# A change to a kernel

A Trainium2 kernel in Tile. Each change is traced through the code before it is run; then its result is given, and at the end why.

## The inputs

From the reference program:

~~~python
D_MODEL = 1024
BATCH = 1
SEQ = 256
DEPTH = 2
GRID_W = 64
CTX_LEN = 256
EPS = 1e-6
POOL_WINDOWS = (2, 4, 8, 16)
POOL_GROUPS = 4
POOL_GROUP_DIM = D_MODEL // 16
POOL_WIDTH = POOL_GROUPS * POOL_GROUP_DIM
SGU_CHUNK = 128
SGU_HEADS = 4
SGU_HEAD_DIM = D_MODEL // 16
SGU_WIDTH = SGU_HEADS * SGU_HEAD_DIM
NA_HEAD_DIM = 64
NA_HEADS = D_MODEL // 128
NA_WIDTH = NA_HEADS * NA_HEAD_DIM
NA_KH = 8
NA_KW = 16
ROPE_THETA = 10000.0
N_BRANCH = 3
D_FF = 4 * D_MODEL
P_END = POOL_WIDTH
U_END = P_END + SGU_WIDTH
VS_END = U_END + SGU_WIDTH
Q_END = VS_END + NA_WIDTH
K_END = Q_END + NA_WIDTH
V_END = K_END + NA_WIDTH
PROJ_COLS = V_END + N_BRANCH * D_MODEL
SPLIT_POINTS = (P_END, U_END, VS_END, Q_END, K_END, V_END)
N_MIXERS = 3
D_FF_2 = 4 * D_MODEL
NORM_EPS = 1e-6
ROPE_BASE = 10000.0
A_HEADS = 8
A_DQK = D_MODEL // (2 * A_HEADS)
A_DV = D_MODEL // A_HEADS
A_CHUNK = 128
A_IN = 2 * A_HEADS * A_DQK + A_HEADS * A_DV + D_MODEL + 4 * A_HEADS
SWA_HEADS = 16
def setup_inputs(seed=0):
    out = dict(first_inputs(seed))
    for name, value in second_inputs(seed + 1).items():
        if name != "x":
            out[name + "_2"] = value
    return out
def setup_inputs(seed=0):
    import zlib
    import numpy as np
    out = dict(_drawn_inputs(seed))
    spreads = {}
    factors = {'na_rpb': 7.042,
     'norm_mix_2': 6.592,
     'norm_ffn_2': 4.599,
     'mlstm_head_norm_2': 8.0,
     'swa_sink_2': 8.0,
     'final_norm_2': 2.797}
    for name, (base, spread) in spreads.items():
        noise = np.random.default_rng([zlib.crc32(name.encode()), seed]).standard_normal(out[name].shape)
        drawn = base * np.exp(spread * noise) if base else spread * noise
        out[name] = jnp.asarray(drawn.astype(out[name].dtype))
    for name, factor in factors.items():
        out[name] = (out[name] * factor).astype(out[name].dtype)
    return out
~~~

## The kernel

This version passes the check below. Parts that the changes do not touch are left out, as marked.

~~~python
from contextlib import contextmanager, nullcontext
from itertools import cycle
import numpy as np
import ml_dtypes
import concourse.bacc as bacc
import concourse.bass as bass
import concourse.tile as tile
from concourse import mybir
from concourse.bass_utils import run_bass_kernel_spmd
F32 = mybir.dt.float32
F32R = mybir.dt.float32r
BF16 = mybir.dt.bfloat16
# ... lines 13 to 15 left out
P = 128
D = 1024
KT = 8
T = 512
L = 256
# ... lines 21 to 24 left out
CTX, LAT = 0, 1
# ... lines 26 to 38 left out
        for _ in range(self.at.count(self.n)):
# ... lines 40 to 42 left out
        for _ in self.parts:
            pass
class Builder:
    def __init__(self, tc, io, stack):
        self.tc, self.nc, self.io = tc, tc.nc, io
# ... lines 48 to 50 left out
        self.ready, self.late = [], []
# ... lines 52 to 55 left out
        self.cp = pool("consts", bufs=1)
# ... lines 57 to 64 left out
    def t(self, tag, shape=(P, T), dt=F32):
        return self.xp.tile(list(shape), dt, tag=tag, bufs=self.SLOTS[tag], name=self.name(tag))
    def T1(self, shape=(P, L)):
        return self.t("T1", shape)
    def sm(self, n, s="sm"):
        return self.xp.tile([P, n], F32, tag="sm", bufs=24, name=self.name(s))
    def ps(self, tag, shape=(P, T), s=None):
        bufs = {"mm": 2, "mx": 1, "S": 2, "T": 2, "acc": 1}[tag]
        return self.pp.tile(list(shape), F32, tag=tag, bufs=bufs, name=self.name(s or tag))
# ... lines 74 to 78 left out
    def act(self, out, in_, func=AF.Copy, **kw):
        return self.nc.scalar.activation(out, in_, func, **kw)
    def stt(self, out, a, scalar, b, op0, op1):
        return self.nc.vector.scalar_tensor_tensor(out, a, scalar, b, op0, op1)
    def mm(self, out, lhsT, rhs, start=True, stop=True, **kw):
        return self.nc.tensor.matmul(out, lhsT=lhsT, rhs=rhs, start=start, stop=stop, **kw)
    def tr(self, out, in_):
        k = in_.shape[0]
        return self.nc.tensor.transpose(out, in_, self.ident[:k, :k])
# ... lines 88 to 115 left out
    def rows_of(self, pss, tiles, ks_of, xs, r0, r1, a, e, steps=None, strict=False):
# ... lines 117 to 137 left out
    def group(self, tiles, ks_of, xs, cols, evac, steps=None):
# ... lines 139 to 149 left out
    def gemm(self, aps, xs, c0, evac, head=0, tail=0, order=(LAT, CTX), pre=None, mid=None, flush=True):
        kt, n = len(xs), len(aps)
        by_stream = [(L, T)] if c0 else [(s * L, (s + 1) * L) for s in order]
        ks_of = lambda d: range(kt)
        i = 0
        while i < n - tail:
            m = max(head, 1) if i == 0 else 1
            cols = by_stream if m > 1 and not self.ready else [(c0, T)]
            tiles = [(i + j, self.ready.pop(0) if self.ready else self.wload(aps[i + j], kt))
                     for j in range(m)]
            steps = Steps(pre, PRE) if pre and i == 0 else None
            self.group(tiles, ks_of, xs, cols[:1], evac, steps)
            if steps:
                steps.finish()
            for ae in cols[1:]:
                for tile in tiles:
                    self.group([tile], ks_of, xs, [ae], evac)
            if m == 1:
                self.drip()
            i += m
        if flush:
            self.flush()
        if tail:
            tiles = [(i + j, self.wload(aps[i + j], kt)) for j in range(tail)]
            self.last_tiles(tiles, ks_of, xs, by_stream, evac, mid)
    def flush(self):
        late, self.late = self.late, []
        for part in late:
            part()
    def last_tiles(self, tiles, ks_of, xs, by_stream, evac, mid):
        steps = Steps(mid, MID) if mid else None
        for s, cols in enumerate(by_stream):
            for tile in tiles:
                self.group([tile], ks_of, xs, [cols], evac, steps if s else None)
        if steps:
            steps.finish()
    def gemm2(self, aps, xs, c0, evac, tail=0, mid=None):
        n = len(aps)
        for i in range(n - tail):
            w = self.wload(aps[i], 8)
            for j in range(2):
                self.group([(2 * i + j, w)], lambda d: range(4 * (d % 2), 4 * (d % 2) + 4),
                           xs, [(c0, T)], evac)
            self.drip()
        if tail:
            tiles = [(2 * i + j, w) for i, w in
                     [(i, self.wload(aps[i], 8)) for i in range(n - tail, n)] for j in range(2)]
            by_stream = [(L, T)] if c0 else [(L, T), (0, L)]
            self.last_tiles(tiles, lambda d: range(4 * (d % 2), 4 * (d % 2) + 4), xs,
                            by_stream, evac, mid)
    def gemm_rows(self, aps, n, xs, banks, evac, between=None, c0=0):
        pss = [self.ps(tag)[:, :n] for tag in banks]
        m = 8 // len(aps)
        for i, ap in enumerate(aps):
            wh, wl = self.ready.pop(0) if self.ready else self.wload(ap, m * n // P)
            for c, ps in enumerate(pss, c0 // P):
                for j in range(m):
                    k = i * m + j
                    xh, xl = (x[:, c * P:(c + 1) * P] for x in xs[k])
                    rh, rl = (x[:, j * n:(j + 1) * n] for x in (wh, wl))
                    self.mm(ps, xh, rh, start=(k == 0), stop=False)
                    self.mm(ps, xh, rl, start=False, stop=False)
                    self.mm(ps, xl, rh, start=False, stop=(k == KT - 1))
                if k == KT - 1:
                    with self.sooner(SOONER):
                        evac(c, ps)
            self.flush()
            if between and 2 * (i + 1) == len(aps):
                between()
            self.drip()
    def load(self, pool, name, shape=None, dt=F32, tag=None):
        src = self.io[name]
# ... lines 222 to 224 left out
    def consts(self):
        nc, cp = self.nc, self.cp
        cs = [self.load(cp, f"c{b}") for b in range(2)]
        self.silu = [cp.tile([P, KT, 2], F32, name=f"silu{b}") for b in range(2)]
        for c, t in zip(cs, self.silu):
            self.act(t, c, AF.Tanh, scale=0.5)
            self.stt(t, t, 1.0, c, ALU.add, ALU.mult)
            nc.vector.tensor_scalar_mul(t, t, 0.5)
        self.ct0 = cp.tile([P, KT, 32], F32, name="ct0")
        nc.vector.memset(self.ct0, 0.0)
        nc.vector.tensor_copy(self.ct0[:, :, 0:2], self.silu[0])
        self.h = cp.tile([P, KT, T], F32, name="h")
        self.sums = cp.tile([P, T], F32, name="sums")
        self.sq_last = {}
        self.ones = cp.tile([P, P], F32, name="ones")
        nc.vector.memset(self.ones, 1.0)
        self.mean = cp.tile([P, 1], F32, name="mean")
        nc.vector.memset(self.mean, 1.0 / D)
# ... lines 243 to 252 stand in the diff
        xs = self.new_xs("A")
        A = cp.tile([P, KT, 2], F32, name="A0_0")
        R = {}
        def squares():
            for s in (LAT, CTX):
                for k in range(KT):
                    self.square(k, s * L, (s + 1) * L, adder=nc.vector)
        def rstd(r, s):
            pr = self.rows(r)
            R[s] = self.T1()
            self.act(R[s], pr)
        def products(half):
            ps = sums[half] = self.ps("acc", (P, L))
            for k in range(KT):
                src = self.io["wfirst"][half, k]
                if half and k < 4:
                    raw = self.t("Y", (P, 2, 512))
                    nc.sync.dma_start(raw, src)
                    raw = [raw[:, i] for i in range(2)]
                else:
                    raw = [self.t("Q" if half else "B") for _ in range(2)]
                    for i in range(2):
                        nc.sync.dma_start(raw[i], src[:, i])
                for g in range(4):
                    ins = self.mm(ps[32 * g:32 * g + 32, :], self.ct0[:, k, :],
                                  raw[g // 2][:, g % 2 * L:g % 2 * L + L],
                                  start=(k == 0), stop=(k == KT - 1))
                if half == 0 and k == 4:
                    with self.tc.issue_after(ins.ins):
                        rs[CTX] = self.variance(CTX)
                        rstd(rs[LAT], LAT)
                if half == 0 and k == KT - 1:
                    with self.tc.issue_after(ins.ins):
                        rstd(rs[CTX], CTX)
                if half and k in (5, 7):
                    second.append(self.wload(ws[1, len(second)], 8, nc.gpsimd))
                yield ins
            if half:
                columns = self.mod_out(0, (0, 1), 4 * half, ps)
                yield
                yield columns()
        def modulated(ks):
            self.norm_scale(0, 0, A, ks)
            for k in ks:
                for s in (LAT, CTX):
                    self.modulate(xs, s, A, self.mod[0][:, 0], R[s], (k,))
# ... lines 299 to 301 left out
        for s, src in ((LAT, "xT"), (CTX, "ctxT")):
            nc.sync.dma_start(self.h[:, :, s * L:(s + 1) * L], self.io[src])
        self.ident = self.load(cp, "ident")
        self.vec = [self.load(cp, "vec0")]
        squares()
        rs[LAT] = self.variance(LAT)
        self.whole(products(0))
        columns = self.mod_out(0, (0, 1), 0, sums[0])
# ... lines 310 to 312 left out
        first.append(self.wload(ws[0, 1], 8))
        modulated(range(1, 4))
        pss = [self.ps(tag) for tag in ("mm", "mm", "mx", "S")]
# ... lines 316 to 321 left out
        def finish(evac):
            self.rows_of(pss, tiles(second), ks_of, xs, 4, KT, 0, T)
            self.take(pss, tiles(second), 0, T, evac)
            self.drip()
        self.vec += [self.load(cp, f"vec{i}") for i in range(1, 4)]
        self.fin = self.load(cp, "fin")
        return xs, finish
    def mod_out(self, i, cgs, f0, ps):
        n = len(cgs)
        rows = self.T1((P, n, P))
        self.act(rows.rearrange("p a b -> p (a b)"), ps)
        def columns():
            pt = self.ps("T", (P, n, P))
            for j, cg in enumerate(cgs):
                ins = self.tr(pt[:, j, :], rows[:, j, :])
                src = pt[:, j, :].rearrange("p (g c) -> p g c", g=4)[:, :, 0:2]
                bias = self.vec[i][:, 16 + cg * 8 + f0:16 + cg * 8 + f0 + 4]
                self.nc.vector.tensor_add(self.mod[i][:, cg, f0:f0 + 4], src,
                                          bias.unsqueeze(2).to_broadcast([P, 4, 2]))
            return ins
        return columns
    def mod_units(self, i, groups):
        w, sc = self.io[f"wmod{i}"], self.silu[i // 2]
        def unit(cg, half, k):
            raw = self.staged(w[cg, k][:, half * 512:half * 512 + 512], 512, cycle(["mraw"]))
            a0, a1 = self.macc[:, 0], self.macc[:, 1]
            alone = i % 2 == 1 and cg >= 2
            if not alone or k % 2 == 0:
                s = LAT if alone else CTX
                if k == 0:
                    self.nc.vector.tensor_scalar_mul(a0, raw, sc[:, k, s:s + 1])
                else:
                    self.stt(a0, raw, sc[:, k, s:s + 1], a0, ALU.mult, ALU.add)
            if not alone or k % 2:
                if k < 2 - (not alone):
                    self.act(a1, raw, scale=sc[:, k, LAT:LAT + 1])
                else:
                    self.act(raw, raw, scale=sc[:, k, LAT:LAT + 1])
# ... lines 360 to 375 stand in the diff
                out += [((i, cg), (lambda cg=cg, half=half, k=k: unit(cg, half, k)))
                        for k in range(KT)]
        return out
    def drip(self):
        self.owed += self.rate
        while self.owed >= 1 and self.pending:
            self.owed -= 1
            self.one()
        self.owed = min(self.owed, 1.0)
    def one(self):
        self.pending.pop(0)[1]()
    def need(self, i, cg):
        while any(key == (i, cg) for key, _ in self.pending):
            self.one()
        self.flush()
    def scales(self, i, which):
        self.need(i, 3 * which)
        self.need(i, 1 + 3 * which)
        a = self.cp.tile([P, KT, 2], F32, name=f"A{i}_{which}")
        self.norm_scale(i, which, a, range(KT))
        return a, self.mod[i][:, 3 * which]
    def norm_scale(self, i, which, a, ks):
        k0, k1 = ks[0], ks[-1] + 1
        g = self.vec[i][:, 8 * which + k0:8 * which + k1].unsqueeze(2)
        self.stt(a[:, k0:k1], self.mod[i][:, 1 + 3 * which, k0:k1], 1.0,
                 g.to_broadcast([P, k1 - k0, 2]), ALU.add, ALU.mult)
    def square(self, k, c0, c1, slot=None, adder=None, **kw):
        slot = c0 // L if slot is None else slot
        sums = self.sums[:, slot * L:(slot + 1) * L]
        sq = sums if k == 0 else self.T1()
# ... lines 406 to 412 left out
    def variance(self, s):
        ps = self.ps("T", (P, 2))
        self.mean_square(ps, s)
        v, r = self.sm(2), self.sm(2)
        self.nc.vector.tensor_scalar(v, ps, EPS, None, ALU.add)
        self.nc.gpsimd.tensor_tensor(r, v, self.m05[:, :2], ALU.pow)
        return r
    def mean_square(self, ps, slot):
        parts = [self.sums[:, slot * L:(slot + 1) * L], self.sq_last.pop(slot)]
        for j in range(2):
            for i, part in enumerate(parts):
                self.mm(ps[:, j:j + 1], part[:, j * P:(j + 1) * P], self.mean,
                        start=(i == 0), stop=(i == 1))
    def rows(self, r):
        n = r.shape[1]
        pr = self.ps("T", (P, n * P))
        for j in range(n):
            self.mm(pr[:, j * P:(j + 1) * P], r[:, j:j + 1].to_broadcast([P, P]), self.ident)
        return pr
    def norm_twice(self, xs, A, S):
        ps = self.ps("T", (P, 4))
        self.mean_square(ps[:, 0:2], LAT)
        self.mean_square(ps[:, 2:4], CTX)
        v, r = self.sm(4), self.sm(4)
        self.nc.vector.tensor_scalar(v[:, 0:2], ps[:, 0:2], EPS, None, ALU.add)
        self.stt(v[:, 2:4], v[:, 0:2], EPS, ps[:, 2:4], ALU.mult, ALU.add)
# ... lines 439 to 441 left out
        R = self.T1()
# ... lines 443 to 449 left out
    def plain_xs(self, A, S):
        xs = []
# ... lines 452 to 456 left out
        def scale(k):
# ... lines 458 to 462 left out
    def norm(self, xs, s, A, S, keep=None):
        v = self.variance(s)
        yield
        R = self.rows(v)
        if s == CTX or keep is not None:
            pr, R = R, self.T1()
            self.act(R, pr)
        if keep is not None:
            keep.append(R)
        self.modulate(xs, s, A, S, R, range(KT))
    def whole(self, parts):
        for _ in parts:
            pass
    def modulate(self, xs, s, A, S, R, ks):
        c0, c1 = s * L, (s + 1) * L
# ... lines 478 to 484 left out
    def new_xs(self, tag, n=KT):
        return [(self.t(tag, dt=F32R), self.t(tag, dt=F32R)) for _ in range(n)]
    def add_to_h(self, g, squares=True, gain=None, then=None):
        def evac(d, ps, c0, c1):
            for s in range(2):
                a, b = max(c0, s * L), min(c1, (s + 1) * L)
                if a < b:
                    hv = self.h[:, d, a:b]
                    self.stt(hv, ps[:, a - c0:b - c0], g[:, d, s:s + 1], hv, ALU.mult, ALU.add)
                    if squares:
                        self.square(d, a, b)
                        if gain is not None:
                            self.square(d, a, b, CTX, scale=gain[:, d:d + 1])
                    if then:
                        then(d)
        return evac
    def mlp(self, i, xs, c0, tag, pre=None, mid=None, before_last=None, gain=None, plain=None):
# ... lines 502 to 506 left out
        def up(q, **kw):
            hs = []
            def evac(j, ps, a, b, bias=0.0):
                n = b - a
                r = self.t("Q")[:, :n]
                self.act(r, ps, AF.Relu, bias=bias)
                sq = self.t("Q")[:, :n]
                self.nc.vector.tensor_mul(sq, r, r)
                if j == len(hs):
                    hs.extend(self.new_xs(tag, 1))
                hi, lo = hs[j]
                self.act(hi[:, a:b], r, AF.Square)
                self.nc.vector.tensor_sub(lo[:, a:b], sq, hi[:, a:b].bitcast(F32))
            aps = [w1[4 * q + j] for j in range(4)]
# ... lines 521 to 540 left out
        up(0, head=3, pre=pre)
# ... lines 542 to 549 left out
        down(7, tail=3, mid=mid)
    def rope(self, dst, src, perm, tab):
        ps = self.ps("T", (P, L))
        self.mm(ps, perm, src)
        t1, t2 = self.T1(), self.T1()
        self.nc.gpsimd.tensor_mul(t1, src, tab[:, 0, :])
        self.nc.vector.tensor_mul(t2, ps, tab[:, 1, :])
        self.nc.vector.tensor_add(dst, t1, t2)
    def to_tokens(self, src, dst, c0):
        n = (T - c0) // P
        pt = self.ps("T", (P, 4, P))
# ... lines 561 to 564 left out
    def put_k(self, kh, kl, c, src):
        for hh in range(2):
            r, o = HALF[hh], HALF[1 - hh]
            self.act(kh[hh][r, c], src[r])
            self.act(kh[hh][o, c], src[r])
            self.nc.vector.tensor_sub(kl[r, c], src[r], kh[hh][r, c].bitcast(F32))
    def put_q(self, q, c, src, scale=1.0):
        for hh in range(2):
            r, o = HALF[hh], HALF[1 - hh]
            self.act(q[r, hh, c], src[r], scale=scale)
            self.stt(q[o, hh, c], src[r], scale, q[r, hh, c].bitcast(F32), ALU.mult, ALU.subtract)
# ... lines 576 to 579 left out
    def attend_lat(self, S, bias, sink=None):
        nc = self.nc
        mx, den = self.sm(4), self.sm(3)
        nc.vector.reduce_max(mx[:, 0:1], S[:, :L], axis=AX.X)
        nc.vector.tensor_tensor_reduce(S[:, L:], S[:, L:], bias, 1.0, mx[:, 0:1],
                                       ALU.add, ALU.max, mx[:, 1:2])
        if sink is None:
            nc.vector.tensor_scalar_mul(mx[:, 2:3], mx[:, 1:2], -1.0)
        else:
            nc.vector.tensor_scalar(mx[:, 2:3], mx[:, 1:2], sink, -1.0, ALU.max, ALU.mult)
        e = self.t("E")
        self.act(e, S, AF.Exp, bias=mx[:, 2:3], accum_out=den[:, 0:1])
        if sink is not None:
            self.act(den[:, 1:2], sink, AF.Exp, bias=mx[:, 2:3])
# ... lines 594 to 596 left out
        pt = self.ps("T", (P, 4, P))
        for b in range(4):
            self.tr(pt[:, b, :], e[:, b * P:(b + 1) * P])
        pT = self.t("W", (P, 4, P))
        self.act(pT, pt)
        return pT
    def attend_ctx(self, q, kh, kl, hh):
        nc = self.nc
        S = self.ps("S", (P, 2, L))
        for qt in range(2):
            self.score(S[:, qt, :], q, slice(qt * P, (qt + 1) * P), kh, kl, hh)
        mx, den = self.sm(4), self.sm(4)
        nc.vector.reduce_max(mx[:, 0:2], S, axis=AX.X)
        nc.vector.tensor_scalar_mul(mx[:, 2:4], mx[:, 0:2], -1.0)
        e = self.t("E")
        for qt in range(2):
            self.act(e[:, qt * L:(qt + 1) * L], S[:, qt, :], AF.Exp, bias=mx[:, 2 + qt:3 + qt],
# ... lines 614 to 619 left out
        pt = self.ps("T", (P, 2, 2, P))
        for qt in range(2):
            for b in range(2):
                self.tr(pt[:, qt, b, :], pn[:, qt, b * P:(b + 1) * P])
        pT = self.t("W", (P, 4, P))
        self.act(pT, pt.rearrange("p a b c -> p (a b) c"))
        return [pT[:, 0:2, :], pT[:, 2:4, :]]
    def weigh(self, o, qt, pts, v, vcols):
        nb = pts[0].shape[1]
        for b in range(nb):
            for hh in range(2):
                self.mm(o[64 * hh:64 * hh + 64, qt, :], v[b][:, vcols[hh]:vcols[hh] + 64],
# ... lines 632 to 635 left out
def block1(b, ph, l, xs, pre, after):
    nc, io = b.nc, b.io
    c0 = 0 if l == 0 else L
    segs = 2 if l == 0 else 1
    swT = b.load(ph, f"swT{l}", tag="swT")
    sgb = b.load(ph, f"sgb{l}", tag="sgb")
    wpl = b.load(ph, f"wpl{l}", tag="wpl")
    if l == 0:
        b.rope1 = b.load(ph, "rope1")
        b.perm1 = b.load(ph, "perm1")
        b.icnt = b.load(ph, "icnt")
    pscale = b.vec[l][:, 64:66]
    b.rate = 0.0 if l else RATES[l][0]
    win = io[f"win{l}"]
    qs, kh, kl = [], [], []
    for _ in range(4):
# ... lines 652 to 673 stand in the diff
        for s in range(c0 // L, 2):
            nc.gpsimd.memset(pads[j][:, s, :PAD], 0.0)
            nc.gpsimd.memset(pads[j][:, s, PAD + L:], 0.0)
        b.act(pads[j][:, c0 // L:, PAD:PAD + L], ps.rearrange("p (s t) -> p s t", t=L))
    u = [b.t("B") for _ in range(2)]
    def evac_first(j, ps, a, e):
        if j < 2:
            b.act(u[j][:, a:e], ps)
        else:
            evac_p(j - 2, ps, a, e)
    vn = {}
    def evac_vs(c, ps):
# ... lines 686 to 688 left out
        nc.vector.tensor_scalar(r[:, 0:1], mv[:, 1:2], EPS, None, ALU.add)
        nc.gpsimd.tensor_tensor(r[:, 1:2], r[:, 0:1], b.m05[:, :1], ALU.pow)
        vn[c] = b.T1()
        nc.vector.tensor_scalar(vn[c], ps, mv[:, 0:1], r[:, 1:2], ALU.subtract, ALU.mult)
    aps = [win[j] for j in (2, 3, 0, 1)] + [io[f"wvs{l}"][j] for j in range(2)]
    if l == 0:
        pre(evac_first)
    else:
        b.gemm(aps[:3], xs, c0, evac_first, head=3)
        b.ready = [b.wload(ap, KT) for ap in aps[3:]]
        b.whole(pre)
        b.gemm(aps[3:4], xs, c0, lambda j, *r: evac_first(j + 3, *r))
    b.gemm_rows(aps[4:], L, xs, ("T", "T", "S", "S")[c0 // P:], evac_vs, c0=c0)
    br = b.new_xs("B", 4)
    b.gemm([win[10 + j] for j in range(2)], xs, 0, evac_k, flush=False)
    for j in range(2):
        pm = b.ps("S", (P, 4, P))
        for c in sorted(vn):
            for hh in range(2):
                hd = 2 * j + hh
                b.mm(pm[64 * hh:64 * hh + 64, c, :], vn[c][:, hd * 64:(hd + 1) * 64], swT[:, hd, :])
        t = b.t("B", (P, 4, P))
        f = c0 // P
        nc.vector.tensor_add(t[:, f:, :], pm[:, f:, :],
                             sgb[:, j, :].unsqueeze(1).to_broadcast([P, 4 - f, P]))
# ... lines 714 to 716 left out
    b.gemm([win[12 + j] for j in range(2)], xs, 0, lambda j, *r: evac_k(j + 2, *r), flush=False)
    pooled = []
    for j in range(2):
        s0 = c0 // L
        p = pads[j][:, s0:]
        lev = b.t("Y", (P, 2, 2, LP))
        x, y = lev[:, 0, s0:], lev[:, 1, s0:]
        eng = nc.gpsimd if j else nc.vector
        add = eng.tensor_add
        add(x[:, :, 1:272], p[:, :, 0:271], p[:, :, 1:272])
        add(y[:, :, 2:270], x[:, :, 1:269], x[:, :, 3:271])
        if j == 1:
            add(x[:, :, 4:268], y[:, :, 2:266], y[:, :, 6:270])
            add(y[:, :, 8:264], x[:, :, 4:260], x[:, :, 12:268])
        t = b.t("B", (P, 2, L))
        for half, sr in ((0, x), (1, y)):
            r0, r1 = 64 * half, 64 * half + 64
            ic = b.icnt[r0:r1, j, :].unsqueeze(1).to_broadcast([64, segs, L])
            eng.tensor_mul(t[r0:r1, s0:], sr[r0:r1, :, PAD:PAD + L], ic)
        eng.tensor_sub(t[:, s0:], t[:, s0:], p[:, :, PAD:PAD + L])
        pooled.append(t.rearrange("p s t -> p (s t)")[:, c0:])
    vt = [b.t("B") for _ in range(4)]
    b.rate = RATES[l][0]
    b.gemm_rows([io[f"wv{l}"][j] for j in range(4)], T, xs, ("S", "S", "mx", "mm"),
                lambda c, ps: b.act(vt[c], ps))
    for j in range(2):
        ps = b.ps("S")[:, c0:]
        b.mm(ps, wpl[:, j, :], pooled[j])
        hi, lo = br[j][0][:, c0:], br[j][1][:, c0:]
        b.act(hi, ps, scale=pscale[:, j:j + 1])
        b.stt(lo, ps, pscale[:, j:j + 1], hi.bitcast(F32), ALU.mult, ALU.subtract)
    at = []
    b.gemm([win[6 + j] for j in range(4)], xs, c0, evac_q)
    for j in range(4):
        a = b.new_xs("Q", 1)[0]
        vcols = (2 * j * 64, (2 * j + 1) * 64)
        o = b.ps("acc", (P, 2, P), s="pv")
        for qt in range(2):
            pts, Ss = [], [b.ps("S") for _ in range(2)]
            for hh in range(2):
                b.score(Ss[hh], qs[j], slice(L + qt * P, L + (qt + 1) * P), kh[j], kl[j], hh)
            for hh in range(2):
                bias = b.T1()
                nc.sync.dma_start(bias, io[f"rpb{l}"][2 * j + hh, qt])
                pts.append(b.attend_lat(Ss[hh], bias))
            b.weigh(o, qt, pts, vt, vcols)
        b.pair_out(o, a, L)
        if l == 0:
            pts = [b.attend_ctx(qs[j], kh[j], kl[j], hh) for hh in range(2)]
            o = b.ps("acc", (P, 2, P), s="pv")
            for qt in range(2):
                b.weigh(o, qt, [p[qt] for p in pts], vt, vcols)
            b.pair_out(o, a, 0)
        at.append(a)
    y = [t[:, i] for t in [b.t("Y", (P, 2, T)) for _ in range(4)] for i in range(2)]
    n = T - c0
    def gate(col, dst):
        b.gemm([win[col]], xs, c0, lambda j, ps, a, e: b.act(dst, ps, AF.Tanh, scale=0.5))
    for d2 in range(4):
        ds = (2 * d2, 2 * d2 + 1)
        gs = [b.t("G") for _ in range(2)]
# ... lines 778 to 780 left out
        w = b.wload(io[f"wps{l}"][d2], 8)
        for j, d in enumerate(ds):
# ... lines 783 to 785 left out
            b.stt(yd, yd, 1.0, ps, ALU.add, ALU.mult)
            ps = b.ps(next(b.banks))[:, :n]
            b.mm3(ps, w, range(4 * j + 2, 4 * j + 4), br[2:4], c0, T)
            b.stt(tg, tg, 1.0, ps, ALU.add, ALU.mult)
            nc.gpsimd.tensor_add(yd, yd, tg)
    ys = b.new_xs("B")
    for d2 in range(4):
        ds = (2 * d2, 2 * d2 + 1)
        ga = [b.t("G") for _ in range(2)]
        for j, d in enumerate(ds):
            gate(34 + d, ga[j][:, c0:])
# ... lines 797 to 803 stand in the diff
    g1 = b.cp.tile([P, KT, 2], F32, name=f"g1_{l}")
    nc.vector.tensor_scalar_mul(g1, b.mod[l][:, 2], 0.5)
    A, S = b.scales(l, 1)
# ... lines 807 to 818 stand in the diff
    i = 2
    mask = b.load(ph, "cmask", dt=BF16)
    pick = ph.tile([P, 64], F32R, name="pick")
    nc.vector.tensor_add(pick, b.ident[:, :64], b.ident[:, 64:])
    identb = ph.tile([P, P], BF16, name="identb")
    nc.vector.tensor_copy(identb, b.ident)
    win = io["mwin"]
    gb = b.vec[i][:, 64:65]
    b.rate = RATES[i][0]
    hn = b.cp.tile([P, 8], F32, name="hn")
    nc.vector.tensor_scalar_mul(hn, b.vec[i][:, 65:73], 0.5)
    gs = b.t("G")
    kT, qT, kt = ([b.t("Q") for _ in range(2)] for _ in range(3))
    v1 = [b.t("Q", (P, 4, 129)) for _ in range(4)]
    def evac_first(j, ps, a, e):
        if j == 0:
            b.act(gs[:, a:e], ps, AF.Identity, bias=gb)
            return
        b.act(kT[j - 1][:, a:e], ps, scale=0.125)
        if e == T:
            return lambda: b.to_tokens(kT[j - 1], lambda c: kt[j - 1][:, c * P:(c + 1) * P], 0)
    b.gemm([win[24], win[4], win[5]], xs, 0, evac_first, head=3,
           order=(CTX, LAT), pre=pre)
# ... lines 842 to 849 left out
    ax = b.t("E")
    b.stt(ax[64:], gs[64:], -1.0, gs[64:], ALU.mult, ALU.min)
    b.act(ax[64:], ax[64:], AF.Exp)
    b.act(ax[64:], ax[64:], AF.Ln, bias=b.ones[64:, 0:1])
    lf = row("E")
    b.stt(lf[0:32], gs[64:96], 0.0, ax[64:96], ALU.min, ALU.subtract)
    b.stt(fore(lf[32:64]), back(gs[96:128]), 0.0, back(ax[96:128]), ALU.min, ALU.subtract)
    bt, e = row("W"), row("W")
    for j in range(4):
        c = slice(j * P, (j + 1) * P)
        nc.vector.tensor_tensor_scan(bt[:, c], b.ones[:64], lf[:, c], 0.0, ALU.mult, ALU.add)
# ... lines 861 to 863 left out
    M = row("W")
    m0 = ph.tile([64, 5], F32, name="m0")
    nc.vector.memset(m0, 0.0)
    for j in range(4):
        c = slice(j * P, (j + 1) * P)
        nc.vector.tensor_tensor_scan(M[:, c], b.ones[:64], e[:, c], m0[:, j:j + 1],
                                     ALU.mult, ALU.max)
# ... lines 871 to 873 left out
    b.act(nM[:64], M, scale=-1.0)
    b.stt(nM[64:], M, -1.0, nM[:64].bitcast(F32), ALU.mult, ALU.subtract)
# ... lines 876 to 881 left out
    dg = b.t("E", (64, 8, 64))
    nc.vector.tensor_mul(dg, b.ident[:64, :64].unsqueeze(1).to_broadcast([64, 8, 64]),
                         md.rearrange("p a b -> p (a b)").unsqueeze(2).to_broadcast([64, 8, 64]))
# ... lines 885 to 887 left out
    def to_cols(src, n):
        nat = row("E")
        nc.vector.tensor_copy(nat[0:32], src[0:32])
        nc.vector.tensor_copy(fore(nat[32:64]), back(src[32:64]))
        pt = b.ps("T", (P, 4, 64))
        for c in range(4):
            b.tr(pt[:, c, :], nat[:, c * P:(c + 1) * P])
        b.act(cols[:, n], pt)
    def spread():
        pb = b.ps("T")
        b.mm(pb, b.ones[:64], dg.rearrange("p a b -> p (a b)"))
        b.act(bc.rearrange("p a b c -> p (a b c)"), pb)
        for hh in range(2):
            r = slice(64 * hh, 64 * hh + 64)
# ... lines 902 to 904 left out
        ws = row("W")
        nc.vector.memset(ws[:, 3 * P:], 0.0)
        for j in range(3):
            c = slice(j * P, (j + 1) * P)
            b.act(ws[:, c], e[:, c], AF.Exp, bias=nml[:, j:j + 1])
# ... lines 910 to 912 left out
        b.act(mt, mt, AF.Exp, scale=-1.0)
        to_cols(mt, 2)
    own = cycle(["mx", "acc"])
    b.banks = cycle(["mm"])
    def project(hf):
        if hf == 0:
            kT, qT, kt, v1 = first
        else:
            kT, qT = (b.t("Y", (P, 2, T)) for _ in range(2))
            kT, qT = ([x[:, i] for i in range(2)] for x in (kT, qT))
            kt = [b.t("Q") for _ in range(2)]
            v1 = [x[:, i] for x in [b.t("Y", (P, 2, 4, 129)) for _ in range(2)] for i in range(2)]
        def evac_k(j, ps, a, e):
            b.act(kT[j][:, a:e], ps, scale=0.125)
            if e == T:
                return lambda: b.to_tokens(kT[j], lambda c: kt[j][:, c * P:(c + 1) * P], 0)
        if hf:
            b.gemm([win[6 + j] for j in range(2)], xs, 0, evac_k)
        b.gemm([win[2 * hf + j] for j in range(2)], xs, 0,
# ... lines 932 to 938 stand in the diff
    def states(hf, kt, v1):
        Cs = [b.t("Q", (P, 2, 2, 129)) for _ in range(3)]
        for dr in range(2):
            for j in range(3):
                c = chunk[dr][j]
                kw = b.T1((P, 4, 64))
                for p in range(2):
                    r0 = 32 * dr + 4 * hf + 2 * p
                    nc.gpsimd.tensor_mul(
                        kw[:, 2 * p:2 * p + 2, :],
                        kt[p][:, c * P:(c + 1) * P].rearrange("p (h d) -> p h d", d=64),
                        cols[:, 1, c, r0:r0 + 2].unsqueeze(2).to_broadcast([P, 2, 64]))
                for p in range(2):
                    pc = b.ps(next(own), (P, 129), s="kv")
                    for hh in range(2):
                        b.mm(pc[64 * hh:64 * hh + 64, :], kw[:, 2 * p + hh, :],
# ... lines 955 to 957 left out
                    else:
                        b.stt(Cs[j][:, dr, p, :], Cs[j - 1][:, dr, p, :],
                              dcol[:, j, dr, 2 * hf + p:2 * hf + p + 1], pc, ALU.mult, ALU.add)
        return Cs
    def heads(hf, kT, qT, v1, Cs):
        hs = [b.t("B", (P, 4, P)) for _ in range(4)]
        for h4 in range(4):
            hd, j, hb = 4 * hf + h4, h4 // 2, 64 * (h4 % 2)
            r = slice(hb, hb + 64)
            if h4 % 2 == 0:
                Ss = [b.ps("S", (P, 4, P)) for _ in range(2)]
                for c in range(4):
                    cc = slice(c * P, (c + 1) * P)
                    for S, rr in zip(Ss, HALF):
                        b.mm(S[:, c, :], kT[j][rr, cc], qT[j][rr, cc])
            S = Ss[h4 % 2]
            for dr in range(2):
                rr = 32 * dr + hd
                step = chunk[dr]
                pm = b.ps("T")
                b.mm(pm, pick[:, rr:rr + 1].to_broadcast([P, P]), (fore, back)[dr](nM))
                qs = b.t("E")
                for c in range(4):
                    if step[c]:
                        cc = slice(c * P, (c + 1) * P)
                        b.act(qs[r, cc], pm[r, cc], AF.Exp, bias=bc[r, 0, step[c], rr:rr + 1])
                for cc in ((slice(P, T),), (slice(0, P), slice(2 * P, T)))[dr]:
                    nc.vector.tensor_mul(qs[r, cc], qs[r, cc], qT[j][r, cc])
                b.mm(pm, identb, mask[:, dr, :].unsqueeze(1).to_broadcast([P, 4, P]), start=False, stop=True, skip_group_check=True)
                W = b.t("W", (P, 4, P))
                for c in range(4):
                    b.act(W[:, c, :], pm[:, c * P:(c + 1) * P], AF.Exp,
                          bias=cols[:, 0, c, rr:rr + 1])
                nc.vector.tensor_mul(W, W, S)
                for c2 in range(2):
                    pn = b.ps(next(own), (P, 2, 129), s="num")
                    for cc in range(2):
                        c = 2 * c2 + cc
                        b.mm(pn[:, cc, :], W[:, c, :], v1[c][:, h4, :],
                             start=True, stop=(step[c] == 0))
                        if step[c]:
                            b.mm(pn[:, cc, :], qs[r, c * P:(c + 1) * P],
# ... lines 1000 to 1002 left out
                    b.stt(dn[:, 2:4], dn[:, 0:2], -1.0, dn[:, 0:2], ALU.mult, ALU.max)
# ... lines 1004 to 1006 left out
                    for cc in range(2):
                        dst = hs[2 * c2 + cc][:, h4, :]
                        if dr == 0:
                            b.act(dst, pn[:, cc, :P], scale=dn[:, 4 + cc:5 + cc])
                        else:
                            b.stt(dst, pn[:, cc, :P], dn[:, 4 + cc:5 + cc], dst,
                                  ALU.mult, ALU.add)
        for c in range(4):
            ss, rs = b.sm(4), b.sm(8)
            for h4 in range(4):
                jk = b.T1((P, P))
                b.act(jk, hs[c][:, h4, :], AF.Square, accum_out=ss[:, h4:h4 + 1])
            nc.vector.tensor_scalar(rs[:, 0:4], ss, 1.0 / P, EPS, ALU.mult, ALU.add)
# ... lines 1020 to 1049 stand in the diff
    nc, io = b.nc, b.io
    i = 3
    rope2 = b.load(ph, "rope2")
    perm2 = b.load(ph, "perm2")
    band = b.load(ph, "band")
    sink = b.load(ph, "sink")
    win = io["swin"]
    kh = [b.t("Q", dt=F32R) for _ in range(4)]
    kl = [b.t("Q", dt=F32R) for _ in range(2)]
# ... lines 1059 to 1087 stand in the diff
        if t < 7:
            project(t + 1)
        a = b.new_xs("A", 1)[0]
        vcols = [(2 * (t // 4) + hh) * 64 for hh in range(2)]
        o = b.ps("acc", (P, 2, P), s="pv")
        for qt in range(2):
            Ss = [b.ps("S") for _ in range(2)]
            for hh in range(2):
                g = t // 4
                b.score(Ss[hh], qs[t], slice(qt * P, (qt + 1) * P), kh[2 * g:2 * g + 2], kl[g], hh)
            pts = [b.attend_lat(Ss[hh], band[:, qt, :],
                                sink[:, 2 * t + hh:2 * t + hh + 1]) for hh in range(2)]
            b.weigh(o, qt, pts, vt, vcols)
        b.pair_out(o, a, L)
        at.append(a)
    b.gemm2([io["swout"][0, d] for d in range(4)], at[:4], L, b.add_to_h(b.mod[i][:, 2], False))
    b.wlow = nc.vector
    A, S = b.scales(i, 1)
    rs, scale = b.plain_xs(A, S)
    b.gemm2([io["swout"][1, d] for d in range(4)], at[4:], L,
            b.add_to_h(b.mod[i][:, 2], then=scale), tail=1)
    xs, R = b.new_xs("B"), []
    b.mlp(i, xs, L, "A", pre=b.norm(xs, LAT, A, S, R), plain=(rs, R))
def build(tc, io):
    from contextlib import ExitStack
    with ExitStack() as stack:
        b = Builder(tc, io, stack)
        nc = tc.nc
        b.consts()
        b.pending = [u for i in range(4) for u in b.mod_units(i, range(0 if i else 2, 6))]
        xs, finish = b.start(io["wup0"])
        def follow(i, tag):
            st = {}
            def mid():
                st["AS"] = b.scales(i, 0)
                st["xs"] = b.new_xs(tag)
                yield from b.norm(st["xs"], LAT, *st["AS"])
            def pre():
                return b.norm(st["xs"], CTX, *st["AS"])
            return st, pre, mid()
        with tc.tile_pool(name="b1", bufs=1) as ph:
            st, pre, mid = follow(1, "A")
            block1(b, ph, 0, xs, finish, dict(mid=mid))
            xs2 = []
            def own_context():
                nc.sync.dma_start(b.h[:, :, :L], io["ctx2T"])
                for k in range(KT):
                    b.square(k, 0, L)
                A, S = b.scales(2, 0)
                xs2.extend(b.new_xs("A"))
                b.whole(b.norm(xs2, CTX, A, S))
                nc.vector.tensor_mul(A[:, :, LAT], A[:, :, LAT], b.fin[:, :KT])
                xs2.append((A, S))
            block1(b, ph, 1, st["xs"], pre(), dict(before_last=own_context, gain=b.fin))
        A, S = xs2.pop()
        with tc.tile_pool(name="b2", bufs=1) as ph:
            st, pre, mid = follow(3, "B")
            block2_mlstm(b, ph, xs2, b.norm_twice(xs2, A, S), dict(mid=mid))
        with tc.tile_pool(name="b3", bufs=1) as ph:
            block2_swa(b, ph, st["xs"], pre())
        R = b.rstd_rows(LAT)
        for k in range(KT):
            t = b.T1()
            b.stt(t, b.h[:, k, L:], b.fin[:, 8 + k:9 + k], R, ALU.mult, ALU.mult)
            nc.sync.dma_start(io["out"][:, k, :], t)
# ... lines 1153 to 1255 left out
    f["mwout"] = _tiles(a["mlstm_w_out_2"][0])
# ... lines 1257 to 1270 left out
def kernel(**inputs):
    arrays = _layout({n: np.asarray(v) for n, v in inputs.items()})
    nc = bacc.Bacc("TRN2", target_bir_lowering=False, num_devices=1)
    io = {n: nc.dram_tensor(n + "_in", v.shape, mybir.dt.from_np(v.dtype),
                            kind="ExternalInput").ap() for n, v in arrays.items()}
    io["out"] = nc.dram_tensor("out_T", (P, KT, L), F32, kind="ExternalOutput").ap()
# ... lines 1277 to 1281 left out
~~~

## The check

Each version is built for the chip and then run in the instruction-level simulator with its race detector on. The run must end, and the outputs must be finite and agree with the reference within bounds. A version can fail by a data race, a semaphore race, a deadlock, NaN or inf, wrong values, a read of memory that it has not written, or a refusal by the build. The simulator fills memory that was never written with NaN and refuses most reads of bytes that still belong to an earlier tile. Tile gives a tile its slot at its first write; tiles of one tag take their slots in the order in which the code first writes them, while other ready work may be reordered; a deadlock over slots is found when the kernel is built.

## Change 1, to the kernel above

~~~diff
--- before.py
+++ after.py
@@ -243,10 +243,6 @@
         self.m05 = cp.tile([P, 8], F32, name="m05")
         nc.vector.memset(self.m05, -0.5)
         self.macc = cp.tile([P, 2, 512], F32, name="macc")
-        self.sel = cp.tile([P, 2, 32], F32, name="sel")
-        nc.vector.memset(self.sel, 0.0)
-        for c in range(2):
-            nc.vector.memset(self.sel[:, c, c:c + 1], 1.0)
         self.mod = [cp.tile([P, 6, KT, 2], F32, name=f"mod{i}") for i in range(4)]
     def start(self, ws):
         nc, cp = self.nc, self.cp
@@ -360,16 +356,17 @@
                     self.nc.gpsimd.tensor_add(a1, a1, raw)
             if k < KT - 1:
                 return
-            ps = self.ps("acc", (P, P))
+            ps = self.ps("acc", (P, 4, 2))
             if alone:
                 self.nc.gpsimd.tensor_add(a0, a0, a1)
-            cs = (LAT,) if alone else (CTX, LAT)
-            for c in cs:
+            s0, f0 = (LAT if alone else CTX), 4 * half
+            for s in range(s0, 2):
                 for g in range(4):
-                    self.mm(ps[32 * g:32 * g + 32, :], self.sel[:, c, :],
-                            (a0, a1)[0 if alone else c][:, g * P:(g + 1) * P],
-                            start=(c == cs[0]), stop=(c == cs[-1]))
-            self.late.append(self.mod_out(i, (cg,), 4 * half, ps))
+                    self.mm(ps[:, g, s:s + 1], (a0, a1)[0 if alone else s][:, g * P:(g + 1) * P],
+                            self.ones[:, 0:1])
+            bias = self.vec[i][:, 16 + cg * 8 + f0:16 + cg * 8 + f0 + 4]
+            self.nc.vector.tensor_add(self.mod[i][:, cg, f0:f0 + 4, s0:], ps[:, :, s0:],
+                                      bias.unsqueeze(2).to_broadcast([P, 4, 2 - s0]))
         out = []
         for cg in groups:
             for half in range(2):
@@ -652,22 +649,25 @@
         kh.append([b.t("Q", dt=F32R) for _ in range(2)])
         kl.append(b.t("Q", dt=F32R))
     def evac_k(j, ps, a, e):
-        t = b.T1()
-        b.act(t, ps[:, L:])
-        b.put_k(kh[j], kl[j], slice(0, L), ps[:, :L])
+        t = b.t("E")
+        b.act(t, ps)
         def rest():
             k = b.T1()
-            b.rope(k, t, b.perm1, b.rope1)
+            b.rope(k, t[:, L:], b.perm1, b.rope1)
+            b.put_k(kh[j], kl[j], slice(0, L), t[:, :L])
             b.put_k(kh[j], kl[j], slice(L, T), k)
         return rest
     def evac_q(j, ps, a, e):
-        q, t, k = b.t("Y", (P, 2, T), F32R), b.T1(), b.T1()
-        b.act(t, ps[:, L - a:], scale=0.125)
-        if c0 == 0:
-            b.put_q(q, slice(0, L), ps[:, :L], 0.125)
-        b.rope(k, t, b.perm1, b.rope1)
-        b.put_q(q, slice(L, T), k)
+        q, t = b.t("Y", (P, 2, T), F32R), b.t("W")
+        b.act(t[:, a:], ps, scale=0.125)
         qs.append(q)
+        def rest():
+            k = b.T1()
+            b.rope(k, t[:, L:], b.perm1, b.rope1)
+            if c0 == 0:
+                b.put_q(q, slice(0, L), t[:, :L])
+            b.put_q(q, slice(L, T), k)
+        return rest
     pads = b.t("Y", (P, 2, 2, LP))
     pads = [pads[:, j] for j in range(2)]
     def evac_p(j, ps, a, e):
@@ -797,7 +797,7 @@
         def evac_a(j, ps, a, e):
             d, t = ds[j], ga[j][:, c0:]
             b.stt(t, t, 1.0, ps, ALU.add, ALU.mult)
-            nc.gpsimd.tensor_add(t, t, y[d][:, c0:])
+            (nc.vector if d > 5 else nc.gpsimd).tensor_add(t, t, y[d][:, c0:])
             b.split(t, ys[d][0][:, c0:], ys[d][1][:, c0:])
         b.gemm2([io[f"wao{l}"][d2]], at, c0, evac_a)
     b.need(l, 2)
@@ -807,12 +807,12 @@
     aps = [io[f"wo{l}"][d] for d in range(8)]
     xs = b.new_xs("A")
     if l == 0:
-        b.gemm(aps, ys, c0, b.add_to_h(g1), tail=3, mid=b.norm(xs, LAT, A, S))
+        b.gemm(aps, ys, c0, b.add_to_h(g1), head=3, tail=3, mid=b.norm(xs, LAT, A, S))
         b.mlp(l, xs, c0, "B", pre=b.norm(xs, CTX, A, S), **after)
     else:
         rs, scale = b.plain_xs(A, S)
         R = []
-        b.gemm(aps, ys, c0, b.add_to_h(g1, then=scale), tail=3)
+        b.gemm(aps, ys, c0, b.add_to_h(g1, then=scale), head=3, tail=3)
         b.mlp(l, xs, c0, "B", pre=b.norm(xs, LAT, A, S, R), plain=(rs, R), **after)
 def block2_mlstm(b, ph, xs, pre, after):
     nc, io = b.nc, b.io
@@ -932,7 +932,7 @@
                lambda j, ps, a, e: b.act(qT[j][:, a:e], ps))
         for c in range(4):
             nc.gpsimd.memset(v1[c][:, :, P:P + 1], 1.0)
-        b.gemm_rows([io["mwv"][hf, j] for j in range(4)], T, xs, ("mm", "mm", "S", "S"),
+        b.gemm_rows([io["mwv"][hf, j] for j in range(4)], T, xs, ("S", "S", "mm", "mm"),
                     lambda c, ps: b.act(v1[c][:, :, 0:P], ps.rearrange("p (h d) -> p h d", d=P)),
                     None if hf else spread)
         return kT, qT, kt, v1
@@ -1020,30 +1020,33 @@
             nc.gpsimd.tensor_tensor(rs[:, 4:8], rs[:, 0:4], b.m05[:, :4], ALU.pow)
             nc.vector.tensor_mul(hs[c], hs[c], rs[:, 4:8].unsqueeze(2).to_broadcast([P, 4, P]))
         return hs
-    def gates_out():
-        go = [b.t("B") for _ in range(8)]
-        b.gemm([win[16 + j] for j in range(8)], xs, 0,
-               lambda j, ps, a, e: b.act(go[j][:, a:e], ps, AF.Tanh, scale=0.5))
-        return go
+    def gates_out(hs):
+        ys = b.new_xs("A")
+        def evac(hd, ps, a, e):
+            go = b.t("B")
+            b.act(go, ps, AF.Tanh, scale=0.5)
+            def rest():
+                pt = b.ps("S")
+                for c in range(4):
+                    b.tr(pt[:, c * P:(c + 1) * P], hs[hd // 4][c][:, hd % 4, :])
+                t = b.t("E")
+                b.stt(t, go, 1.0, pt, ALU.add, ALU.mult)
+                b.act(ys[hd][0], t, scale=hn[:, hd:hd + 1])
+                b.stt(ys[hd][1], t, hn[:, hd:hd + 1], ys[hd][0].bitcast(F32),
+                      ALU.mult, ALU.subtract)
+            return rest
+        b.gemm([win[16 + j] for j in range(8)], xs, 0, evac)
+        return ys
     prj = project(0)
     hs = [heads(0, prj[0], prj[1], prj[3], states(0, prj[2], prj[3]))]
     prj = project(1)
     hs.append(heads(1, prj[0], prj[1], prj[3], states(1, prj[2], prj[3])))
-    go = gates_out()
-    ys = b.new_xs("A")
-    for hd in range(8):
-        pt = b.ps("S")
-        for c in range(4):
-            b.tr(pt[:, c * P:(c + 1) * P], hs[hd // 4][c][:, hd % 4, :])
-        t = b.t("E")
-        b.stt(t, go[hd], 1.0, pt, ALU.add, ALU.mult)
-        b.act(ys[hd][0], t, scale=hn[:, hd:hd + 1])
-        b.stt(ys[hd][1], t, hn[:, hd:hd + 1], ys[hd][0].bitcast(F32), ALU.mult, ALU.subtract)
+    ys = gates_out(hs)
     b.banks = cycle(["mm", "mm", "mx"])
     b.need(i, 2)
     A, S = b.scales(i, 1)
     xs = b.new_xs("B")
-    b.gemm([io["mwout"][d] for d in range(8)], ys, 0, b.add_to_h(b.mod[i][:, 2]), tail=3,
+    b.gemm([io["mwout"][d] for d in range(8)], ys, 0, b.add_to_h(b.mod[i][:, 2]), head=3, tail=3,
            mid=b.norm(xs, LAT, A, S))
     b.mlp(i, xs, 0, "A", pre=b.norm(xs, CTX, A, S), **after)
 def block2_swa(b, ph, xs, pre):
@@ -1059,29 +1062,31 @@
     vt = [b.t("Q", (P, 2, L)) for _ in range(2)]
     vt = [t[:, i] for t in vt for i in range(2)]
     def evac_k(j, ps, a, e):
-        if a < L:
-            b.put_k(kh[2 * j:2 * j + 2], kl[j], slice(0, L), ps[:, :L - a])
-        if e > L:
-            t, k = b.T1(), b.T1()
-            b.act(t, ps[:, max(L - a, 0):])
-            def rest():
+        t = b.T1()
+        b.act(t, ps)
+        def rest():
+            k = t
+            if a == L:
+                k = b.T1()
                 b.rope(k, t, perm2, rope2)
-                b.put_k(kh[2 * j:2 * j + 2], kl[j], slice(L, T), k)
-            return rest
-    def query(ps):
-        t, q = b.T1(), b.T1()
+            b.put_k(kh[2 * j:2 * j + 2], kl[j], slice(a, e), k)
+        return rest
+    def query(_, ps, a, e):
+        t, out = b.T1(), b.t("Q", (P, 2, L), F32R)
         b.act(t, ps, scale=0.125)
-        b.rope(q, t, perm2, rope2)
-        out = b.t("Q", (P, 2, L), F32R)
-        b.put_q(out, slice(0, L), q)
-        return out
+        qs.append(out)
+        def rest():
+            q = b.T1()
+            b.rope(q, t, perm2, rope2)
+            b.put_q(out, slice(0, L), q)
+        return rest
     b.gemm([win[8 + j] for j in range(2)], xs, 0, evac_k, head=2, pre=pre, flush=False)
-    b.gemm_rows([io["swv"][j] for j in range(2)], L, xs, ("mm", "mm", "mx", "S"),
+    b.gemm_rows([io["swv"][j] for j in range(2)], L, xs, ("S", "S", "mm", "mm"),
                 lambda c, ps: b.act(vt[c], ps))
     at = []
     qs = []
     def project(t):
-        b.gemm([win[t]], xs, L, lambda _, ps, a, e: qs.append(query(ps)))
+        b.gemm([win[t]], xs, L, query)
     b.wlow = nc.gpsimd
     project(0)
     for t in range(8):
~~~

### Trace

1. Hunks in order.
- `consts`: `self.sel` and its memsets go.
- `mod_units`: the "acc" tile becomes (P, 4, 2), filled by one-column matmuls against `ones[:, 0:1]`. A direct `tensor_add` into `mod[i][:, cg, f0:f0 + 4, s0:]` replaces the deferred `mod_out`.
- `block1` `evac_k`, `evac_q`: the whole `ps` is copied to an "E" or "W" tile; `put_k`, `put_q` and rope move into `rest`.
- `evac_a`: the add runs on VectorE for d = 6, 7.
- `wo` and `mwout` gemms: `head=3`.
- `mwv`, `swv` `gemm_rows`: banks ("S", "S", "mm", "mm").
- `gates_out`: "A" tiles `ys` are written per head in `rest`, using "B", "S", "E".
- `block2_swa` `evac_k`, `query`: a T1 copy of `ps`, remainder deferred.

2. Removed `sel`. Its only printed user was the old matmul in `unit`; `products` uses `ct0`. No name is left dangling.

3. Values of the new `mod` matmuls. `lhsT` is `a[:, g*128:(g+1)*128]` (K = 128, M = 128) and `rhs` is a [128, 1] column of ones. So `ps[p, g, s]` is the partition sum of `a[:, 128g + p]`. The old path put that sum in row 32g + c, column p, and transposed it to `[p, g, c]`, which is the same layout. Where the unit is not `alone`, `CTX, LAT = 0, 1` pairs `a0` with s = 0 and `a1` with s = 1.

4. Do eight `start=True` matmuls in one bank spoil each other? The tile takes 32 bytes per partition, with outputs at byte 8g + 4s, each fp32-aligned. The Trainium skill, "PSUM — Partial Sum Buffer", states that a first matmul clears the written-bits of the bank but not the data, and warns against two accumulation groups open together. Each matmul here has `start=True, stop=True`, so nothing accumulates and earlier columns stay readable. The add takes one PSUM input, `ps[:, :, s0:]`, which covers exactly the columns of `range(s0, 2)`.

5. Which bytes of `mod` are written? `alone = i % 2 == 1 and cg >= 2`.
- i = 0, cg = 2 and i = 1, cg = 0, 1: s0 = 0, both columns.
- i = 1, cg = 2: s0 = 1; half 0 writes `mod[1][:, 2, 0:4, 1:]`, half 1 writes `[:, 2, 4:8, 1:]`.
- i = 3, cg = 5, the last: column 1 only.

The old code wrote column 0 as well. `sel[:, LAT, :]` gave zero in row 32g, and `mod_out` added the bias over `[:, :, 0:2]`. That write left with the removed block. `self.mod = [cp.tile([P, 6, KT, 2], ...)]` has no memset after it, `start` calls `mod_out` for i = 0 only, and `mod_out` has no other printed caller. Column 0 of `mod[1]` and `mod[3]`, groups 2 to 5, now has no printed writer.

6. Who reads those bytes? `scales(1, 0)` reads groups 0 and 1, both fully written. Then, in `block1` with l = 1, after `b.need(l, 2)`:
`nc.vector.tensor_scalar_mul(g1, b.mod[l][:, 2], 0.5)`.
The operand is [P, 8, 2], both columns. Group 2 starts at byte 2 × 8 × 2 × 4 = 128 of each row, and the CTX elements at bytes 128, 136, …, 184 were never written. The next line, `b.scales(l, 1)`, reaches `norm_scale`, whose `self.mod[i][:, 1 + 3 * which, k0:k1]` is group 4, again both columns. `scales(3, 1)` repeats this on `mod[3]`. With c0 = L, `add_to_h` uses only `g[:, d, 1:2]`, so the NaN in `g1[:, :, 0]` does not reach `h` by that path. The read itself happens on every schedule: half of the operand is unwritten memory.

7. `block1` `evac_k`. The gemms run with c0 = 0 and m = 1, so `ps` is (P, 512) and matches the "E" tile. `act(t, ps)` writes it all before `rest` reads `t[:, L:]` and `t[:, :L]`. In `put_k` the `tensor_sub` inputs `src[r]` and `kh[hh][r, c]` are now both in SBUF and start at the same partition, 0 or 64. That satisfies the same-quadrant rule in the Trainium skill, "VectorE: DVE Perf Modes". `group` and `SLOTS` are left out.

8. `evac_q`. For l = 0, a = 0 and `t[:, 0:]` has 512 columns. For l = 1, a = 256 and `t[:, 256:]` matches the 256-column `ps`; `t[:, :L]` is read only under `c0 == 0`. The factor 0.125 is applied once, in the copy, and `put_q` defaults to 1.0. This gemm keeps `flush=True`, so every `rest` is traced before `b.score` reads `qs[j]`.

9. `evac_a`. The VectorE add sits between the `stt` on `t` and `split`; both inputs start at partition 0, and Tile tracks the dependence on `t`.

10. `head=3, tail=3`, n = 8. The trips are i = 0 (tiles 0 to 2), then 3, 4, and the tail 5 to 7. For l = 0 the head runs (256, 512) first and (0, 256) second; per stream d still arrives as 0, 1, 2, …, so `square` with k = 0 writes `sums` first. Three tiles at once fit the cycle "mm", "mm", "mx", set just before `mwout`. For l = 1 `by_stream` is the single range (256, 512).

11. Bank swaps. Two "S" and two "mm" tiles equal the `bufs` of 2 and 2. `spread` and `rope` take "T", a different tag, so they do not wait on these four.

12. `gates_out`: can `ys` ("A") block against `xs`, also "A"? `ys[0][0]` is now first written after head 0, while `xs` is read until head 7. If "A" has no spare slot, that write stalls, holding one "E" tile, and later `pt` tiles queue on "S". The remaining heads need "mm" and a "B" tile `go` each. At worst 8 `go` and 8 `hs` tiles are live, the count the old list `go` already held, and Tile may move the Tanh copies ahead. After head 7 `xs` is released and `ys` proceeds. No cycle forms from the printed lines; the slot counts and the tags in `wload` are left out.

13. `block2_swa`. With `head=2`, n = 2, the columns are (256, 512) then (0, 256), provided `self.ready` is empty, so `ps` is 256 wide like T1. `a == L` ropes the latent half, and the context half passes `k = t`. `gemm_rows` calls `self.flush()` after its first weight tile, ahead of any `score`. In `query`, `project` flushes, so `out` is written before `qs[t]` is read.

14. Weighing. The read in step 6 is certain and is first met at `g1` in layer 1. A slot deadlock (steps 7, 12) would come earlier, at build, but it is only possible and rests on unseen counts. The unwritten column could instead be reported as NaN in `g1`, or pass unnoticed, since the latent path ignores it. The check names a read of unwritten memory as a failure, so the version is expected to fail there.

Verdict before the run: it reads memory that it has not written, or goes out of bounds (chance of passing: 22 in 100).

### Result

The version read memory that it had not written, or went out of bounds.

~~~text
RuntimeError: Attempt to read data for sbuf tensor mod1_92 (id: 18) accessed memory that's partially uninitialized
~~~

## Trying a fix

Step 5 found it and step 6 named the first printed reader: `mod1_92` is `mod[1]`, partially uninitialized in its CTX column of groups 2 to 5. The repair can define those bytes in `mod[1]` and `mod[3]` before any reader; at allocation, one place serves every reader.

~~~diff
--- before.py
+++ after.py
@@ -245,4 +245,6 @@
         self.macc = cp.tile([P, 2, 512], F32, name="macc")
         self.mod = [cp.tile([P, 6, KT, 2], F32, name=f"mod{i}") for i in range(4)]
+        for i in (1, 3):
+            nc.vector.memset(self.mod[i][:, 2:, :, CTX], 0.0)
     def start(self, ws):
         nc, cp = self.nc, self.cp
~~~

The memsets cover exactly the columns that `alone` units skip, so `g1` and `norm_scale` read finite values in layers 1 and 3. Zero replaces the old bias there, which matters only if a left-out line uses the context column; the printed latent path does not. No tile is added, and the build already got past slot allocation. A later fault in the hunks of `block2_mlstm` or `block2_swa` could still show. Chance of passing: 88 in 100.

The patched version passed the check.

The run confirms that defining column 0 of groups 2 to 5 in `mod[1]` and `mod[3]` suffices for the check; it was not run on a chip. The patch cures the unwritten read at allocation and keeps all of the change, at the cost of two memsets. Narrowing `g1`, and `norm_scale` with `which` = 1 only, to LAT in these layers would be another place (with `which` = 0 the CTX norm still needs its column), but readers in left-out lines are unconfirmed. No hunk was tested alone.

## Why change 1 failed

The rule comes from the message: a VectorE input that holds any unwritten byte is refused, whether or not the result is used later. Before the change `mod_out` protected these readers, since it wrote `[:, cg, f0:f0 + 4]`, both columns, from `[:, :, 0:2]`.

Likely only the checker objects: with c0 = L, `add_to_h` uses `g[:, d, s:s + 1]` for s = 1 only, and the `norm` fed by `scales(l, 1)` runs for LAT only. Part of `plain_xs` and the lines of `mlp` that may read group 5 are left out, so those consumers are unconfirmed.

The trace in hindsight. Steps 5 and 6 decided it, and the bytes 128 to 184 recount correctly.

The result settles the doubts of step 14: the read is refused, neither passed over nor reported as NaN, and no slot deadlock arose at build (steps 7, 12). Steps 7, 8, 10, 12 and 13 rested in part on left-out lines such as `group`, `SLOTS` and `wload`; the patched version keeps the new `evac_k`, `evac_q`, `head=3`, `gates_out` and `query`, and passes. The further unwritten reads of step 6, group 4 in `norm_scale` for `mod[1]` and `mod[3]`, are covered by the same memsets.

To carry over. When a change narrows the slice a producer writes into a table such as `mod` (here `s0:` in place of both columns), list every reader of that table and compare slices. The simulator refuses a full-width VectorE read of partly unwritten SBUF even where the unwritten column is ignored later.
